# A change to a kernel

A Trainium2 kernel in Tile. Each change is traced through the code before it is run; then its result is given, and at the end why.

## The inputs

From the reference program:

~~~python
D_MODEL = 1024
BATCH = 1
SEQ = 256
DEPTH = 2
DEC_BATCH = 1
DEC_SEQ = 256
PAST_LEN = 128
DN_HEADS = 4
DN_DK = 128
DN_DV = 128
DN_QK_W = DN_HEADS * DN_DK
DN_WIDTH = DN_HEADS * DN_DV
CONV_K = 5
CHUNK = 64
DA_HEADS = 4
DA_DQK = 64
DA_DV = 2 * DA_DQK
DA_QK_W = DA_HEADS * 2 * DA_DQK
DA_WIDTH = DA_HEADS * DA_DV
Q_BLOCK = 128
D_FF = 2816
N_BRANCH = 2
NORM_EPS = 1e-6
SUBLN_EPS = 1e-5
SPLIT_SIZES = (DN_QK_W, DN_QK_W, DN_WIDTH, DN_WIDTH, 2 * DN_HEADS, 2 * DN_HEADS,
               DA_QK_W, DA_QK_W, DA_WIDTH, N_BRANCH * D_MODEL)
N_IN = 2 * DN_QK_W + 2 * DN_WIDTH + 4 * DN_HEADS + 2 * DA_QK_W + DA_WIDTH + N_BRANCH * D_MODEL
CONV_CH = 2 * DN_QK_W + DN_WIDTH
kernel_name = 'hybrid_bidir_deltanet_diffattn_encoder'
_drawn_inputs = setup_inputs
def setup_inputs(seed: int = 0) -> dict:
    key = jax.random.key(seed)
    ks = jax.random.split(key, 24)
    f32 = jnp.float32
    nrm = lambda k, shape, scale: jax.random.normal(k, shape, f32) * scale
    gain = lambda k, shape: 1.0 + 0.02 * jax.random.normal(k, shape, f32)
    dt = jnp.exp(jax.random.uniform(ks[9], (DEPTH, 2, DN_HEADS), f32,
                                    minval=math.log(1e-3), maxval=math.log(1e-1)))
    return {
        'x_prompt': nrm(ks[0], (BATCH, SEQ, D_MODEL), 1.0),
        'x_sample': nrm(ks[1], (DEC_BATCH, DEC_SEQ, D_MODEL), 1.0),
        'ffn1_norm': gain(ks[2], (DEPTH, D_MODEL)),
        'ffn1_wg': nrm(ks[3], (DEPTH, D_MODEL, D_FF), D_MODEL ** -0.5),
        'ffn1_wu': nrm(ks[4], (DEPTH, D_MODEL, D_FF), D_MODEL ** -0.5),
        'ffn1_wd': nrm(ks[5], (DEPTH, D_FF, D_MODEL), D_FF ** -0.5),
        'mix_norm': gain(ks[6], (DEPTH, D_MODEL)),
        'w_in': nrm(ks[7], (DEPTH, D_MODEL, N_IN), D_MODEL ** -0.5),
        'conv_w': nrm(ks[8], (DEPTH, CONV_K, CONV_CH), CONV_K ** -0.5),
        'dn_a_log': jnp.log(jax.random.uniform(ks[10], (DEPTH, 2, DN_HEADS), f32, minval=1.0, maxval=16.0)),
        'dn_dt_bias': dt + jnp.log(-jnp.expm1(-dt)),
        'dn_out_norm': gain(ks[11], (DEPTH, DN_DV)),
        'diff_lambda': nrm(ks[12], (DEPTH, 4, DA_DQK), 0.1),
        'diff_subln': gain(ks[13], (DEPTH, DA_DV)),
        'w_branch_dn': nrm(ks[14], (DEPTH, DN_WIDTH, D_MODEL), DN_WIDTH ** -0.5),
        'w_branch_da': nrm(ks[15], (DEPTH, DA_WIDTH, D_MODEL), DA_WIDTH ** -0.5),
        'w_out': nrm(ks[16], (DEPTH, D_MODEL, D_MODEL), D_MODEL ** -0.5),
        'ffn2_norm': gain(ks[17], (DEPTH, D_MODEL)),
        'ffn2_wg': nrm(ks[18], (DEPTH, D_MODEL, D_FF), D_MODEL ** -0.5),
        'ffn2_wu': nrm(ks[19], (DEPTH, D_MODEL, D_FF), D_MODEL ** -0.5),
        'ffn2_wd': nrm(ks[20], (DEPTH, D_FF, D_MODEL), D_FF ** -0.5),
        'final_norm': gain(ks[21], (D_MODEL,)),
    }
def setup_inputs(seed=0):
    import zlib
    import numpy as np
    out = dict(_drawn_inputs(seed))
    spreads = {}
    factors = {'ffn1_norm': 3.953,
     'dn_out_norm': 27.812,
     'diff_subln': 20.99,
     'ffn2_norm': 5.479,
     'final_norm': 7.554,
     'diff_lambda': 3.483}
    for name, (base, spread) in spreads.items():
        noise = np.random.default_rng([zlib.crc32(name.encode()), seed]).standard_normal(out[name].shape)
        drawn = base * np.exp(spread * noise) if base else spread * noise
        out[name] = __import__('jax').numpy.asarray(drawn.astype(out[name].dtype))
    for name, factor in factors.items():
        out[name] = (out[name] * factor).astype(out[name].dtype)
    return out
~~~

## The kernel

This version passes the check below. Parts that the changes do not touch are left out, as marked.

~~~python
import math
from contextlib import ExitStack
import concourse.bass as bass
from concourse import mybir
F32 = mybir.dt.float32
F32R = mybir.dt.float32r
BF16 = mybir.dt.bfloat16
AF = mybir.ActivationFunctionType
ALU = mybir.AluOpType
AX = mybir.AxisListType
PSUM = bass.MemoryType.PSUM
P = 128
D = 1024
NT = 4
TOK = 512
DFF = 2816
DEPTH = 2
H = 4
SCALE_Q = 128 ** -0.5
# ... lines 20 to 25 stand in the diff
    p, f = np.arange(P)[:, None], np.arange(P)[None, :]
    c = np.zeros((P, C_W), np.float32)
    c[:, C_ID:C_ID + P] = p == f
# ... lines 29 to 39 left out
    return c, m.reshape(P, N_MASK * P)
def trunk_kernel(tc, I, O, dbg=None, depth=DEPTH, stop=None):
    nc = tc.nc
# ... lines 43 to 55 stand in the diff
        cnt = [0]
        def nm(s):
            cnt[0] += 1
# ... lines 59 to 64 stand in the diff
            return pd.tile(list(shape), F32, tag=tag, name=nm(tag))
# ... lines 66 to 76 stand in the diff
            for j in range(2):
                x.append(u((P, D)))
                nc.sync.dma_start(x[-1], I[n][0, j * P:(j + 1) * P, :])
        cst = p1.tile([P, C_W], F32, name="cst")
        A.dma_start(cst, I["consts"])
        ident = cst[:, C_ID:C_ID + P]
        triu, tril = cst[:, C_TU:C_TU + P], cst[:, C_TL:C_TL + P]
# ... lines 84 to 92 left out
        pb = bank("n")
# ... lines 94 to 111 left out
        def bc(ap, n=H):
            return ap.rearrange("p (a b) -> p a b", a=1).broadcast_to([P, n, ap.shape[1]])
# ... lines 114 to 122 left out
        V.tensor_reduce(lsum, lprod, axis=AX.X, op=ALU.add)
# ... lines 124 to 126 left out
        lam = p1.tile([P, 2], F32, name="lam")
        subln = p1.tile([P, 2], F32, name="subln")
        dng = p1.tile([P, 2], F32, name="dng")
        V.tensor_tensor(lam, lsum[:, :, 0], lsum[:, :, 1], op=ALU.subtract)
        for l in range(DEPTH):
# ... lines 132 to 143 stand in the diff
            if dst is None:
                hi = pw.tile(shp, F32R, tag="whi", name=nm("wh"))
# ... lines 146 to 153 stand in the diff
            return [split(rv[:, :, j:j + step]) for j in range(0, n, step)]
        def proj(ps, w, xT, c0=0, c1=TOK, m0=0):
            (wh, wl), (xh, xl) = w, xT
            n = wh.shape[1]
            o, m = ps[:, c0:c1], slice(m0, m0 + P)
            for k in range(n):
                T.matmul(o, wh[:, k, m], xh[:, k, c0:c1], start=k == 0, stop=False)
                T.matmul(o, wh[:, k, m], xl[:, k, c0:c1], start=False, stop=False)
                T.matmul(o, wl[:, k, m], xh[:, k, c0:c1], start=False, stop=k == n - 1)
# ... lines 163 to 173 left out
        def norm_T(g, gain, xT):
# ... lines 175 to 183 left out
            dst = slice(g * 256, g * 256 + 256)
            for kk in range(0, 8, 2):
                ps = bank("n", (P, 2, 256))
                for k in (0, 1):
                    for j in range(2):
                        q, c = divmod(kk + k, 4)
                        T.transpose(ps[:, k, j * P:(j + 1) * P], xn[j][q][:, c * P:(c + 1) * P], ident)
                for k in (0, 1):
                    gk = gain[:, kk + k:kk + k + 1]
                    A.activation(xh[:, kk + k, dst], ps[:, k, :], AF.Copy, scale=gk)
                    V.scalar_tensor_tensor(xl[:, kk + k, dst], ps[:, k, :], gk, xh[:, kk + k, dst].bitcast(F32),
                                           op0=ALU.mult, op1=ALU.subtract)
# ... lines 196 to 202 stand in the diff
                T.matmul(ps, sh[:, a], wl, start=False, stop=False)
                T.matmul(ps, sl[:, a], wh, start=False, stop=k == nk - 1)
            def evac(ps, t, d):
# ... lines 206 to 219 stand in the diff
                            keep += two
                        elif k + 2 < nk:
                            for kk, wk in two:
                                for t in range(NT):
                                    one(ps[t], t, kk, wk)
                        else:
                            for t in range(NT):
                                for kk, wk in two:
                                    one(ps[t], t, kk, wk)
                                evac(ps[t], t, d)
                if keep:
                    for g in range(2):
                        for t in (2 * g, 2 * g + 1):
                            for kk, wk in keep:
                                one(ps[t], t, kk, wk)
                            evac(ps[t], t, d)
                        after(g)
        def ffn(wg, wu, wd, xT, after):
            def gate(pg, pu_, f, hh, hl):
                s = tmp()
                A.activation(s, pg, AF.Silu)
                V.tensor_tensor(s, s, pu_, op=ALU.mult)
                h = hh[f // 2][:, f % 2, :]
                A.copy(h, s)
                V.tensor_tensor(hl[f // 2][:, f % 2, :], s, h.bitcast(F32), op=ALU.subtract)
# ... lines 245 to 252 stand in the diff
                        bs = [bank_alt() for _ in range(4)]
                        for g in range(2):
                            for b, w in zip(bs, (gs[0], us[0], gs[1], us[1])):
                                proj(b, w, xT, g * 256, g * 256 + 256)
                        for j in range(2):
                            gate(bs[2 * j], bs[2 * j + 1], f + j, hh, hl)
                    else:
                        for j in range(2):
                            pg, pu_ = bank_alt(), bank_alt()
                            proj(pg, gs[j], xT)
                            proj(pu_, us[j], xT)
# ... lines 264 to 270 stand in the diff
            xs = []
            for t in range(NT):
                s = pdr.tile([P, D], F32, tag=f"xs{t}", name=nm("xs"))
# ... lines 274 to 325 stand in the diff
            b2 = lambda ap: ap.rearrange("p (o t) h -> p o t h", o=1).broadcast_to([P, 2, NT, H])
            tb = small("tb", S)
            ua = small("ua", S)
            for d in range(2):
                A.activation(tb[:, d], pba[:, :, d * H:d * H + H], AF.Tanh, scale=0.5)
                V.tensor_tensor(ua[:, d], pba[:, :, 8 + d * H:8 + d * H + H],
# ... lines 332 to 368 left out
            cl = small("cl", S)
            cv = small("cv", S)
# ... lines 371 to 375 left out
            egc = small("egc", S)
            A.activation(egc, ngc, AF.Exp, scale=-1.0)
            kdc = small("kdc", S)
            V.tensor_tensor(flat(kdc), pg[:, 2:4, :], flat(ngc), op=ALU.add)
# ... lines 380 to 397 stand in the diff
                    E = []
                    for d in range(2):
                        rows = bank("n", (P, H, P))
                        for h in range(H):
                            T.matmul(rows[:, h, :], gl[:, d, t, h:h + 1].broadcast_to([P, P]), (triu, tril)[d],
                                     start=True, stop=True)
                        e = dtmp("E")
                        for h in range(H):
# ... lines 406 to 421 stand in the diff
                    pk = bank("d", (P, H, P))
# ... lines 423 to 430 stand in the diff
                    G_.tensor_tensor(gi, s["G"][:, c], bc(msk[:, 6, :]), op=ALU.mult)
                    G_.tensor_tensor(gi, gi, bc(ident), op=ALU.add)
                    n_, m_ = bank("n", (P, H, P)), bank("n", (P, H, P))
                    for h in range(H):
                        T.matmul(n_[:, h, :], gi[:, h, :], ident, start=h == 0, stop=False, skip_group_check=True)
# ... lines 436 to 441 stand in the diff
                        G_.tensor_tensor(gm, s["G"][:, c], bc(msk[:, 6 + lev, :]), op=ALU.mult)
                        V.tensor_tensor(r, nn[c], bc(msk[:, lev - 1, :]), op=ALU.mult)
                        V.tensor_tensor(sm, mm[c], bc(msk[:, lev - 1, :]), op=ALU.mult)
                        pp = bank("d", (P, H, P))
# ... lines 446 to 535 stand in the diff
                        V.scalar_tensor_tensor(s_.rearrange("p a b -> p (a b)"), dist, -SLOPES[h],
                                               ps.rearrange("p a b -> p (a b)"), op0=ALU.mult, op1=ALU.add)
                        mx = small("mx", (2,), 2)
                        V.tensor_reduce(mx, s_, axis=AX.X, op=ALU.max)
                        V.tensor_scalar(mx, mx, -1.0, None, op0=ALU.mult)
                        z_ = small("zz", (2,), 4)
# ... lines 542 to 626 stand in the diff
                hi, lo = [], []
                for h0 in (0, 2):
                    a, b = u(dt=F32R), u(dt=F32R)
                    for g in range(2):
                        c = slice(g * 256, g * 256 + 256)
                        A.copy(a[:, :, c], o[g][:, h0:h0 + 2, :])
                        V.tensor_tensor(b[:, :, c], o[g][:, h0:h0 + 2, :], a[:, :, c].bitcast(F32), op=ALU.subtract)
# ... lines 634 to 636 left out
            oda = parts(aq)
            odn = parts(yq)
            mh, ml = [], []
            def branch(ps, wk, o, m0):
                (wh, wl), (oh, ol), m = wk, o, slice(m0, m0 + P)
                for k in range(H):
                    h_, l_ = oh[k // 2][:, k % 2, :], ol[k // 2][:, k % 2, :]
                    T.matmul(ps, wh[:, k, m], h_, start=k == 0, stop=False)
                    T.matmul(ps, wh[:, k, m], l_, start=False, stop=False)
                    T.matmul(ps, wl[:, k, m], h_, start=False, stop=k == H - 1)
            for m0 in range(0, 8, 2):
# ... lines 648 to 655 stand in the diff
                    branch(b1, wda[(m0 % 4) // 2], oda, j * P)
                    branch(b2_, wdn[(m0 % 4) // 2], odn, j * P)
                    t0, t2 = tmp(), tmp()
                    A.activation(t0, b0, AF.Tanh, scale=0.5)
                    V.scalar_tensor_tensor(t2, t1[m0 // 2][:, j, :], 1.0, b1, op0=ALU.add, op1=ALU.mult)
                    V.scalar_tensor_tensor(t0, t0, 1.0, b2_, op0=ALU.add, op1=ALU.mult)
                    V.tensor_tensor(t0, t0, t2, op=ALU.add)
                    A.copy(mh[-1][:, j, :], t0)
                    V.tensor_tensor(ml[-1][:, j, :], t0, mh[-1][:, j, :].bitcast(F32), op=ALU.subtract)
# ... lines 665 to 679 stand in the diff
                V.tensor_scalar(r, r, 32.0, None, op0=ALU.mult)
# ... lines 681 to 687 stand in the diff
            def to_norm(which, ll):
                def f(g):
                    if g == 0:
                        nxt.append(new_xT())
# ... lines 692 to 697 left out
            xT = nxt[-1]
# ... lines 699 to 701 left out
def kernel(**inputs):
# ... lines 703 to 705 left out
    from concourse.bass_utils import run_bass_kernel_spmd
    nc = bacc.Bacc("TRN2", target_bir_lowering=False, num_devices=1)
    arrays = {f"in_{n}_dram": np.ascontiguousarray(inputs[n]) for n in _INS}
    arrays["in_consts_dram"], arrays["in_masks_dram"] = shape_consts()
# ... lines 710 to 716 stand in the diff
~~~

## The check

Each version is built for the chip and then run in the instruction-level simulator with its race detector on. The run must end, and the outputs must be finite and agree with the reference within bounds. A version can fail by a data race, a semaphore race, a deadlock, NaN or inf, wrong values, a read of memory that it has not written, or a refusal by the build. The simulator fills memory that was never written with NaN and refuses most reads of bytes that still belong to an earlier tile. Tile gives a tile its slot at its first write; tiles of one tag take their slots in the order in which the code first writes them, while other ready work may be reordered; a deadlock over slots is found when the kernel is built.

## Change 1, to the kernel above

~~~diff
--- before.py
+++ after.py
@@ -20,6 +20,7 @@
 C_ID, C_TU, C_TL, C_E = 0, 128, 256, 384
 C_W = C_E + 512
 N_MASK = 15
+AHEAD = 1500
 SLOPES = [2.0 ** (-2.0 * (h + 1)) for h in range(H)]
 def shape_consts():
     import numpy as np
@@ -43,13 +44,15 @@
     with ExitStack() as st:
         pool = lambda name, bufs, **k: st.enter_context(tc.tile_pool(name=name, bufs=bufs, **k))
         p1 = pool("p1", 1)
-        pu = pool("pu", 20)
+        pu = pool("pu", 14)
+        pv_ = pool("pv", 6)
         pr = pool("pr", 2)
         pw = pool("pw", 4)
         pt = pool("pt", 4)
         pd = pool("pd", 2)
         psm = pool("psm", 1)
-        psf = pool("psf", 2, space=PSUM)
+        psf = pool("psf", 1, space=PSUM)
+        psx = pool("psx", 1, space=PSUM)
         psd = pool("psd", 2, space=PSUM)
         psn = pool("psn", 4, space=PSUM)
         pdr = pool("pdr", 1, space=bass.MemoryType.DRAM)
@@ -59,6 +62,8 @@
             return f"{s}{cnt[0]}"
         def u(shape=(P, 2, TOK), dt=F32):
             return pu.tile(list(shape), dt, tag="u", name=nm("u"))
+        def uv(shape=(P, 2, TOK), dt=F32):
+            return pv_.tile(list(shape), dt, tag="v", name=nm("v"))
         def tmp(shape=(P, TOK)):
             return pt.tile(list(shape), F32, tag="t", name=nm("t"))
         def dtmp(tag, shape=(P, H, P)):
@@ -66,11 +71,11 @@
         def small(tag, shape, bufs=1):
             return psm.tile([P] + list(shape), F32, tag=tag, name=nm(tag), bufs=bufs)
         def bank(k, shape=(P, TOK)):
-            return {"f": psf, "d": psd, "n": psn}[k].tile(list(shape), F32, tag="b", name=nm("ps"))
+            return {"f": psf, "a": psx, "d": psd, "n": psn}[k].tile(list(shape), F32, tag="b", name=nm("ps"))
         alt = [0]
-        def bank_alt(seq="nfnd"):
+        def bank_alt(seq="nfndnand", shape=(P, TOK)):
             alt[0] += 1
-            return bank(seq[alt[0] % len(seq)])
+            return bank(seq[alt[0] % len(seq)], shape)
         V, A, G_, T = nc.vector, nc.scalar, nc.gpsimd, nc.tensor
         x = []
         for n in ("x_prompt", "x_sample"):
@@ -132,12 +137,15 @@
             li = 0.8 - 0.6 * math.exp(-0.3 * l)
             V.tensor_scalar(lam[:, l:l + 1], lam[:, l:l + 1], li, None, op0=ALU.add)
             V.tensor_scalar(subln[:, l:l + 1], pcol[:, 0, 50 + l:51 + l], 1.0 - li, None, op0=ALU.mult)
+        nlam = p1.tile([P, 2], F32, name="nlam")
+        V.tensor_scalar(nlam, lam, -1.0, None, op0=ALU.mult)
         V.tensor_scalar(dng, pcol[:, 0, 48:50], 0.5, None, op0=ALU.mult)
         def wraw(src):
             k, n = src.shape[0] // P, src.shape[1]
             r = pr.tile([P, 2048], F32, tag="raw", name=nm("raw"))
             v = r[:, :k * n].rearrange("p (k n) -> p k n", k=k)
-            nc.sync.dma_start(v, src.rearrange("(k p) n -> p k n", p=P))
+            with tc.high_priority(offset=AHEAD):
+                nc.sync.dma_start(v, src.rearrange("(k p) n -> p k n", p=P))
             return v
         def split(rv, dst=None):
             shp = list(rv.shape)
@@ -146,8 +154,9 @@
                 lo = pw.tile(shp, F32R, tag="wlo", name=nm("wl"))
             else:
                 hi, lo = dst
-            A.copy(hi, rv)
-            V.tensor_tensor(lo, rv, hi.bitcast(F32), op=ALU.subtract)
+            with tc.high_priority(offset=AHEAD):
+                A.copy(hi, rv)
+                V.tensor_tensor(lo, rv, hi.bitcast(F32), op=ALU.subtract)
             return hi, lo
         def wcols(w, c0, n=256, step=P):
             rv = wraw(w[:, c0:c0 + n])
@@ -196,7 +205,7 @@
         def new_xT():
             return (p1.tile([P, 8, TOK], F32R, tag="xth", name=nm("xth")),
                     p1.tile([P, 8, TOK], F32R, tag="xtl", name=nm("xtl")))
-        def rowproj(src, w, nk, scale, after=None, tail=8):
+        def rowproj(src, w, nk, scale, after=None, tail=8, hold=None):
             def one(ps, t, k, wk):
                 (sh, sl), (wh, wl), a = src(k), wk, slice(t * P, (t + 1) * P)
                 T.matmul(ps, sh[:, a], wh, start=k == 0, stop=False)
@@ -206,14 +215,14 @@
                 dst = x[t][:, d * TOK:(d + 1) * TOK]
                 V.scalar_tensor_tensor(dst, ps, scale, dst, op0=ALU.mult, op1=ALU.add)
             for d in range(2):
-                ps = [bank(b) for b in ("nnnn" if d == 0 else "ffdd")]
+                ps = [bank(b) for b in ("nnnn" if d == 0 else "ddfa")]
                 keep = []
                 for k0 in range(0, nk, 4):
                     n = min(4, nk - k0)
                     rv = wraw(w[k0 * P:(k0 + n) * P, d * TOK:(d + 1) * TOK])
                     for k in range(k0, k0 + n, 2):
                         held = after is not None and d == 1 and k >= nk - tail
-                        dst = (u((P, 2, TOK), F32R), u((P, 2, TOK), F32R)) if held and k < nk - 2 else None
+                        dst = (hold(dt=F32R), hold(dt=F32R)) if held and k < nk - 2 else None
                         hi, lo = split(rv[:, k - k0:k - k0 + 2, :], dst)
                         two = [(k + j, (hi[:, j, :], lo[:, j, :])) for j in range(2)]
                         if held:
@@ -245,8 +254,9 @@
             for f0, f1 in ((0, 12), (12, 22)):
                 hh, hl = [], []
                 for f in range(0, f1 - f0, 2):
-                    hh.append(u(dt=F32R))
-                    hl.append(u(dt=F32R))
+                    mem = u if f < 10 else uv
+                    hh.append(mem(dt=F32R))
+                    hl.append(mem(dt=F32R))
                     gs = wcols(wg, (f0 + f) * P)
                     us = wcols(wu, (f0 + f) * P)
                     if f0 + f == 0:
@@ -264,7 +274,7 @@
                             gate(pg, pu_, f + j, hh, hl)
                 def src(k, hh=hh, hl=hl):
                     return hh[k // 2][:, k % 2, :], hl[k // 2][:, k % 2, :]
-                rowproj(src, wd[f0 * P:f1 * P, :], f1 - f0, 0.5, after if f1 == 22 else None)
+                rowproj(src, wd[f0 * P:f1 * P, :], f1 - f0, 0.5, after if f1 == 22 else None, hold=uv)
         def mixer(l, xT, after):
             w = I["w_in"][l]
             gt = lambda: [u((P, H, 256)) for _ in range(2)]
@@ -274,52 +284,57 @@
                 G_.dma_start(s, x[t])
                 xs.append(s)
             yk, yq, yv = gt(), gt(), gt()
-            vtok = [u() for _ in range(2)]
             def conv(ps, ch, dst, h):
                 tap = lambda t: pcol[:, 1, l * 60 + t * 12 + ch:l * 60 + t * 12 + ch + 1]
-                a = tmp()
+                q, a = dtmp("RS"[h % 2], (P, TOK)), dtmp("PM"[h % 2], (P, TOK))
+                A.copy(q, ps)
                 A.activation(a, ps, AF.Copy, scale=tap(2))
-                a3, p3 = a.rearrange("p (g t) -> p g t", g=2), ps.rearrange("p (g t) -> p g t", g=2)
+                a3, p3 = a.rearrange("p (g t) -> p g t", g=2), q.rearrange("p (g t) -> p g t", g=2)
                 for t in (0, 1, 3, 4):
                     s = t - 2
                     o = a3[:, :, max(0, -s):256 - max(0, s)]
                     V.scalar_tensor_tensor(o, p3[:, :, max(0, s):256 + min(0, s)], tap(t), o, op0=ALU.mult, op1=ALU.add)
-                th = tmp()
-                A.activation(th, a, AF.Tanh, scale=0.5)
+                A.activation(q, a, AF.Tanh, scale=0.5)
                 for g in range(2):
                     c = slice(g * 256, g * 256 + 256)
-                    V.scalar_tensor_tensor(dst[g][:, h, :], th[:, c], 1.0, a[:, c], op0=ALU.add, op1=ALU.mult)
+                    V.scalar_tensor_tensor(dst[g][:, h, :], q[:, c], 1.0, a[:, c], op0=ALU.add, op1=ALU.mult)
             pss = bank("d", (P, 2, NT, H))
             def sumsq(y, h, which):
-                sq = tmp()
+                sq = dtmp("E", (P, TOK))
                 for g in range(2):
                     G_.tensor_tensor(sq[:, g * 256:g * 256 + 256], y[g][:, h, :], y[g][:, h, :], op=ALU.mult)
                 for t in range(NT):
                     T.matmul(pss[:, which, t, h:h + 1], sq[:, t * P:(t + 1) * P], ones, start=True, stop=True)
-            ws = wcols(w, 512) + wcols(w, 768)
-            bs = [bank(b) for b in "nnff"]
-            for g in range(2):
-                for b, wk in zip(bs, ws):
-                    proj(b, wk, xT, g * 256, g * 256 + 256)
-            for h in range(H):
-                conv(bs[h], 4 + h, yk, h)
-                sumsq(yk, h, 0)
-            for y, c0, ch0 in ((yq, 0, 0), (yv, 1024, 8)):
+            for n, (y, c0, ch0) in enumerate(((yk, 512, 4), (yq, 0, 0), (yv, 1024, 8))):
+                if n == 0:
+                    ws = wcols(w, c0) + wcols(w, c0 + 256)
+                    bs = [bank("n") for _ in range(4)]
+                    for g in range(2):
+                        for b, wk in zip(bs, ws):
+                            proj(b, wk, xT, g * 256, g * 256 + 256)
                 for h0 in (0, 2):
-                    for j, wk in enumerate(wcols(w, c0 + h0 * P)):
-                        b = bank_alt("nf")
-                        proj(b, wk, xT)
+                    if n:
+                        ws = wcols(w, c0 + h0 * P)
+                    for j in range(2):
+                        if n:
+                            b = bank_alt("nnfa")
+                            proj(b, ws[j], xT)
+                        else:
+                            b = bs[h0 + j]
                         conv(b, ch0 + h0 + j, y, h0 + j)
-                        if y is yq:
-                            sumsq(yq, h0 + j, 1)
+                        if n < 2:
+                            sumsq(y, h0 + j, n)
             (bh, bl), = wcols(w, 2048, 16, 16)
+            bb = bank("n")
+            for k in range(8):
+                T.matmul(bb[:16, :], bh[:, k, :], xT[0][:, k, :], start=k == 0, stop=False)
+                T.matmul(bb[:16, :], bh[:, k, :], xT[1][:, k, :], start=False, stop=False)
+                T.matmul(bb[:16, :], bl[:, k, :], xT[0][:, k, :], start=False, stop=k == 7)
+            bs_ = dtmp("C", (P, TOK))
+            A.copy(bs_[:16, :], bb[:16, :])
             pba = bank("n", (P, NT, 16))
             for t in range(NT):
-                a = slice(t * P, (t + 1) * P)
-                for k in range(8):
-                    T.matmul(pba[:, t, :], xT[0][:, k, a], bh[:, k, :], start=k == 0, stop=False)
-                    T.matmul(pba[:, t, :], xT[0][:, k, a], bl[:, k, :], start=False, stop=False)
-                    T.matmul(pba[:, t, :], xT[1][:, k, a], bh[:, k, :], start=False, stop=k == 7)
+                T.transpose(pba[:, t, :], bs_[:16, t * P:(t + 1) * P], ident[:16, :16])
             S = (2, NT, H)
             pv = lambda ap: ap.rearrange("p t (d h) -> p t d h", d=2)
             tv = lambda ap: ap.rearrange("p d t h -> p t d h")
@@ -380,18 +395,24 @@
             A.activation(kdc, kdc, AF.Exp)
             nck = small("nck", S)
             V.scalar_tensor_tensor(nck, cl, -1.0, egc, op0=ALU.mult, op1=ALU.mult)
+            def bch1(c):
+                return c.rearrange("p (h o) -> p h o", o=1).broadcast_to([P, H, P])
             def bch(c, d, t):
                 return c[:, d, t, :].rearrange("p (h o) -> p h o", o=1).broadcast_to([P, H, P])
+            vt = []
             for t in range(NT):
                 g, c = divmod(t, 2)
-                pb = bank("d", (P, H, P))
-                for h in range(H):
-                    T.transpose(pb[:, h, :], yv[g][:, h, c * P:(c + 1) * P], ident)
-                A.copy(vtok[g][:, c, :].rearrange("p (h e) -> p h e", h=H), pb)
-            four = lambda ap: ap.rearrange("p (h e) -> p h e", h=H)
-            def dn_setup(g):
-                s = dict(G=u((P, 2, H, P)), af=u((P, 2, H, P)), ab=u((P, 2, H, P)), kd=u((P, 2, H, P)),
-                         nf=u((P, 2, H, P)), nb=u((P, 2, H, P)))
+                vt.append(yv[g][:, :, c * P:(c + 1) * P])
+            def dn_values(g):
+                for c in range(2):
+                    pb = bank("d", (P, H, P))
+                    for h in range(H):
+                        T.transpose(pb[:, h, :], vt[2 * g + c][:, h, :], ident)
+                    A.copy(vt[2 * g + c], pb)
+                    yield 0.3
+            def dn_setup(g, s):
+                for n in ("G", "af", "ab", "kd"):
+                    s[n] = uv((P, 2, H, P))
                 for c in range(2):
                     t = 2 * g + c
                     tok = slice(c * P, (c + 1) * P)
@@ -406,16 +427,20 @@
                             A.activation(e[:, h, :], rows[:, h, :], AF.Abs, bias=ngc[:, d, t, h:h + 1])
                         A.activation(e, e, AF.Exp, scale=-1.0)
                         E.append(e)
-                    kk, kq = bank("d", (P, H, P)), bank("d", (P, H, P))
+                        yield 0.9
+                    kk, kq = bank("n", (P, H, P)), bank("n", (P, H, P))
                     for h in range(H):
                         T.matmul(kk[:, h, :], yk[g][:, h, tok], yk[g][:, h, tok], start=True, stop=True)
+                    yield 0.9
                     for h in range(H):
                         T.matmul(kq[:, h, :], yk[g][:, h, tok], yq[g][:, h, tok], start=True, stop=True)
+                    yield 0.9
                     for d, (incl, strict, a) in enumerate(((triu, slow, s["af"]), (tril, supp, s["ab"]))):
                         e, a = E[d], a[:, c]
                         G_.tensor_tensor(a, e, bc(incl), op=ALU.mult)
-                        G_.tensor_tensor(e, e, bc(strict), op=ALU.mult)
-                        G_.tensor_tensor(e, e, bch(cl, d, t), op=ALU.mult)
+                        for h in range(H):
+                            V.scalar_tensor_tensor(e[:, h, :], e[:, h, :], cl[:, d, t, h:h + 1], strict,
+                                                   op0=ALU.mult, op1=ALU.mult)
                         V.tensor_tensor(a, a, kq, op=ALU.mult)
                     G_.tensor_tensor(E[0], E[0], E[1], op=ALU.add)
                     V.tensor_tensor(s["G"][:, c], E[0], kk, op=ALU.mult)
@@ -423,8 +448,8 @@
                     for h in range(H):
                         T.transpose(pk[:, h, :], yk[g][:, h, tok], ident)
                     V.tensor_tensor(s["kd"][:, c], pk, bch(kdc, c, t), op=ALU.mult)
-                return s
-            def dn_inv(g, s):
+                    yield 0.4
+            def dn_inverse(g, s):
                 nn, mm = [], []
                 for c in range(2):
                     gi = dtmp("P")
@@ -436,6 +461,7 @@
                     T.matmul(m_, ident, gi, start=True, stop=False, skip_group_check=True)
                     nn.append(n_)
                     mm.append(m_)
+                    yield 1.7
                 for lev in range(1, 7):
                     for c in range(2):
                         gm, r, sm, p_ = dtmp("M"), dtmp("R"), dtmp("S"), dtmp("P")
@@ -446,90 +472,102 @@
                         for h in range(H):
                             T.matmul(pp[:, h, :], gm[:, h, :], r[:, h, :], start=True, stop=True)
                         A.copy(p_, pp)
+                        yield 0.9
                         for h in range(H):
                             T.matmul(nn[c][:, h, :], sm[:, h, :], p_[:, h, :], start=False, stop=lev == 6,
                                      skip_group_check=True)
+                        yield 0.9
                         if lev < 6:
                             for h in range(H):
                                 T.matmul(mm[c][:, h, :], p_[:, h, :], sm[:, h, :], start=False, stop=lev == 5,
                                          skip_group_check=True)
+                            yield 0.9
+                s["nb"] = uv((P, 2, H, P))
                 for c in range(2):
-                    V.tensor_tensor(s["nf"][:, c], nn[c], bc(triu), op=ALU.mult)
                     V.tensor_tensor(s["nb"][:, c], nn[c], bc(tril), op=ALU.mult)
-            def dn_chain(g, s, z):
-                bv2, qs, delta = {}, {}, {}
-                Sd = {}
-                order = ((0, 1), (1, 0))
-                vt = [four(vtok[g][:, c, :]) for c in range(2)]
-                nd = (s["nf"], s["nb"])
+                    V.tensor_tensor(s["G"][:, c], nn[c], bc(triu), op=ALU.mult)
+            def dn_chain(g, s):
+                order, nd = ((0, 1), (1, 0)), (s["G"], s["nb"])
+                vg = vt[2 * g:2 * g + 2]
+                d1 = uv((P, 2, H, P))
+                delta, Sd, bv2 = {}, {}, {}
+                def mm4(lhs, rhs):
+                    pp = bank("d", (P, H, P))
+                    for h in range(H):
+                        T.matmul(pp[:, h, :], lhs[:, h, :], rhs[:, h, :], start=True, stop=True)
+                    return pp
                 for d in range(2):
                     c = order[d][0]
                     bv = dtmp("B")
-                    G_.tensor_tensor(bv, vt[c], bch(cv, d, 2 * g + c), op=ALU.mult)
-                    pp = bank("d", (P, H, P))
-                    for h in range(H):
-                        T.matmul(pp[:, h, :], nd[d][:, c, h, :], bv[:, h, :], start=True, stop=True)
-                    A.copy(s["G"][:, d], pp)
-                    delta[d, c] = s["G"][:, d]
+                    G_.tensor_tensor(bv, vg[c], bch(cv, d, 2 * g + c), op=ALU.mult)
+                    A.copy(d1[:, d], mm4(nd[d][:, c], bv))
+                    delta[d, c] = d1[:, d]
+                    yield 0.9
                 for d in range(2):
                     c, c2 = order[d]
                     bv2[d] = dtmp("B")
-                    G_.tensor_tensor(bv2[d], vt[c2], bch(cv, d, 2 * g + c2), op=ALU.mult)
-                    pp = bank("d", (P, H, P))
-                    for h in range(H):
-                        T.matmul(pp[:, h, :], s["kd"][:, c, h, :], delta[d, c][:, h, :], start=True, stop=True)
+                    G_.tensor_tensor(bv2[d], vg[c2], bch(cv, d, 2 * g + c2), op=ALU.mult)
                     Sd[d] = dtmp("C")
-                    A.copy(Sd[d], pp)
+                    A.copy(Sd[d], mm4(s["kd"][:, c], delta[d, c]))
+                    yield 0.9
                 for d in range(2):
                     c2 = order[d][1]
                     tok, t = slice(c2 * P, (c2 + 1) * P), 2 * g + c2
-                    pp = bank("d", (P, H, P))
-                    for h in range(H):
-                        T.matmul(pp[:, h, :], yk[g][:, h, tok], Sd[d][:, h, :], start=True, stop=True)
+                    pp = mm4(yk[g][:, :, tok], Sd[d])
                     for h in range(H):
                         V.scalar_tensor_tensor(bv2[d][:, h, :], pp[:, h, :], nck[:, d, t, h:h + 1], bv2[d][:, h, :],
                                                op0=ALU.mult, op1=ALU.add)
+                    yield 0.9
                 for d in range(2):
                     c2 = order[d][1]
                     tok, t = slice(c2 * P, (c2 + 1) * P), 2 * g + c2
-                    pp = bank("d", (P, H, P))
-                    for h in range(H):
-                        T.matmul(pp[:, h, :], yq[g][:, h, tok], Sd[d][:, h, :], start=True, stop=True)
-                    V.tensor_tensor(vt[c2], pp, bch(egc, d, t), op=ALU.mult)
+                    V.tensor_tensor(vg[c2], mm4(yq[g][:, :, tok], Sd[d]), bch(egc, d, t), op=ALU.mult)
+                    yield 0.9
                 for d in range(2):
                     c2 = order[d][1]
-                    pp = bank("d", (P, H, P))
-                    for h in range(H):
-                        T.matmul(pp[:, h, :], nd[d][:, c2, h, :], bv2[d][:, h, :], start=True, stop=True)
-                    A.copy(s["kd"][:, d], pp)
+                    A.copy(s["kd"][:, d], mm4(nd[d][:, c2], bv2[d]))
                     delta[d, c2] = s["kd"][:, d]
+                    yield 0.9
                 for c in (1, 0):
                     t = 2 * g + c
                     pp = bank("d", (P, H, P))
                     for h in range(H):
                         T.matmul(pp[:, h, :], s["af"][:, c, h, :], delta[0, c][:, h, :], start=True, stop=False)
                         T.matmul(pp[:, h, :], s["ab"][:, c, h, :], delta[1, c][:, h, :], start=False, stop=True)
-                    V.tensor_tensor(vt[c], vt[c], pp, op=ALU.add)
+                    V.tensor_tensor(vg[c], vg[c], pp, op=ALU.add)
+                    yield 1.7
+                for c in (1, 0):
+                    t = 2 * g + c
                     oss = small("oss", (H,), 2)
                     jk = dtmp("C")
                     for h in range(H):
-                        A.activation(jk[:, h, :], vt[c][:, h, :], AF.Square, accum_out=oss[:, h:h + 1])
+                        A.activation(jk[:, h, :], vg[c][:, h, :], AF.Square, accum_out=oss[:, h:h + 1])
                     V.tensor_tensor(oss, oss, rq2[:, t, :], op=ALU.mult)
                     V.tensor_scalar(oss, oss, 1.0 / P, 1e-6, op0=ALU.mult, op1=ALU.add)
                     orr = rstd_of(oss, "orr")
                     V.tensor_tensor(orr, orr, rqs[:, t, :], op=ALU.mult)
-                    G_.tensor_tensor(vt[c], vt[c], orr.rearrange("p (h o) -> p h o", o=1).broadcast_to([P, H, P]), op=ALU.mult)
+                    G_.tensor_tensor(vg[c], vg[c], bch1(orr), op=ALU.mult)
                     pp = bank("d", (P, H, P))
                     for h in range(H):
-                        T.transpose(pp[:, h, :], vt[c][:, h, :], ident)
+                        T.transpose(pp[:, h, :], vg[c][:, h, :], ident)
                     tok = slice(c * P, (c + 1) * P)
                     V.scalar_tensor_tensor(yq[g][:, :, tok], pp, dng[:, l:l + 1], z[g][:, :, tok], op0=ALU.mult, op1=ALU.mult)
-            def attn(g, aq, ak, av):
+                    yield 0.4
+            def dn_stream():
+                for g in range(2):
+                    s = {}
+                    yield from dn_values(g)
+                    yield from dn_setup(g, s)
+                    yield from dn_inverse(g, s)
+                    yield from dn_chain(g, s)
+            def attn(g):
+                four = lambda ap: ap.rearrange("p (h e) -> p h e", h=H)
+                rz = small("rz", (2, H), 2)
                 for h in range(H):
                     sc, zz = [], []
                     for m in range(2):
                         r = slice(m * 64, m * 64 + 64)
-                        ps = bank("f", (P, 2, 256))
+                        ps = bank("a", (P, 2, 256))
                         for qt in range(2):
                             T.matmul(ps[:, qt, :], aq[g][r, h, qt * P:(qt + 1) * P], ak[g][r, h, :], start=True, stop=True)
                         s_ = tmp((P, 2, 256))
@@ -542,85 +580,107 @@
                         for qt in range(2):
                             A.activation(s_[:, qt, :], s_[:, qt, :], AF.Exp, bias=mx[:, qt:qt + 1],
                                          accum_out=z_[:, qt:qt + 1])
-                        V.reciprocal(z_, z_)
                         sc.append(s_)
                         zz.append(z_)
-                    V.tensor_tensor(zz[1], zz[1], lam[:, l:l + 1].broadcast_to([P, 2]), op=ALU.mult)
+                        yield 0.9
+                    V.reciprocal(rz[:, :, h], zz[0])
+                    V.reciprocal(zz[1], zz[1])
+                    V.tensor_tensor(zz[1], zz[1], zz[0], op=ALU.mult)
+                    V.tensor_tensor(zz[1], zz[1], nlam[:, l:l + 1].broadcast_to([P, 2]), op=ALU.mult)
                     at = tmp((P, 2, 256))
                     for qt in range(2):
-                        G_.tensor_scalar(sc[1][:, qt, :], sc[1][:, qt, :], zz[1][:, qt:qt + 1], None, op0=ALU.mult)
-                        V.scalar_tensor_tensor(sc[0][:, qt, :], sc[0][:, qt, :], zz[0][:, qt:qt + 1], sc[1][:, qt, :],
-                                               op0=ALU.mult, op1=ALU.subtract)
-                    pat = bank("f", (P, 2, 256))
+                        V.scalar_tensor_tensor(sc[0][:, qt, :], sc[1][:, qt, :], zz[1][:, qt:qt + 1], sc[0][:, qt, :],
+                                               op0=ALU.mult, op1=ALU.add)
+                    pat = bank("a", (P, 2, 256))
                     for qt in range(2):
                         for kt in range(2):
                             T.transpose(pat[:, kt, qt * P:(qt + 1) * P], sc[0][:, qt, kt * P:(kt + 1) * P], ident)
                     A.copy(at, pat)
-                    po_ = bank("f", (P, 2, P))
+                    yield 0.4
+                    po_ = bank("a", (P, 2, P))
                     for qt in range(2):
                         for kt in range(2):
                             T.matmul(po_[:, qt, :], at[:, kt, qt * P:(qt + 1) * P], av[g][:, kt, h * P:(h + 1) * P],
                                      start=kt == 0, stop=kt == 1)
                     A.copy(av[g][:, :, h * P:(h + 1) * P], po_)
+                    yield 0.9
                 for qt in range(2):
                     o4 = four(av[g][:, qt, :])
                     oss = small("ass", (H,), 2)
                     jk = tmp((P, H, P))
                     for h in range(H):
                         A.activation(jk[:, h, :], o4[:, h, :], AF.Square, accum_out=oss[:, h:h + 1])
+                    for _ in range(2):
+                        V.tensor_tensor(oss, oss, rz[:, qt, :], op=ALU.mult)
                     V.tensor_scalar(oss, oss, 1.0 / P, 1e-5, op0=ALU.mult, op1=ALU.add)
                     orr = rstd_of(oss, "arr")
-                    G_.tensor_tensor(o4, o4, orr.rearrange("p (h o) -> p h o", o=1).broadcast_to([P, H, P]), op=ALU.mult)
-                    pp = bank("f", (P, H, P))
+                    V.tensor_tensor(orr, orr, rz[:, qt, :], op=ALU.mult)
+                    G_.tensor_tensor(o4, o4, bch1(orr), op=ALU.mult)
+                    pp = bank("a", (P, H, P))
                     for h in range(H):
                         T.transpose(pp[:, h, :], o4[:, h, :], ident)
                     A.activation(aq[g][:, :, qt * P:(qt + 1) * P], pp, AF.Copy, scale=subln[:, l:l + 1])
-            dA = dn_setup(0)
-            dn_inv(0, dA)
-            aq, ak = gt(), gt()
+                    yield 0.4
+            z, aq, ak = gt(), gt(), gt()
             av = [u() for _ in range(2)]
-            for dst, c0, sc in ((aq, 2064, 0.125), (ak, 2576, 1.0)):
+            def fill_stream():
                 for h0 in (0, 2):
-                    for j, wk in enumerate(wcols(w, c0 + h0 * P)):
+                    for j, wk in enumerate(wcols(w, 1536 + h0 * P)):
                         b = bank("f")
                         proj(b, wk, xT)
                         for g in range(2):
-                            A.activation(dst[g][:, h0 + j, :], b[:, g * 256:g * 256 + 256], AF.Copy, scale=sc)
-            for n in range(2):
-                rv = wraw(w[:, 3088 + n * 256:3344 + n * 256])
-                for j in range(2):
-                    wh, wl = split(rv[:, :, j * P:(j + 1) * P])
-                    b = bank("f", (P, NT, P))
-                    for t in range(NT):
-                        a = slice(t * P, (t + 1) * P)
-                        for k in range(8):
-                            T.matmul(b[:, t, :], xT[0][:, k, a], wh[:, k, :], start=k == 0, stop=False)
-                            T.matmul(b[:, t, :], xT[0][:, k, a], wl[:, k, :], start=False, stop=False)
-                            T.matmul(b[:, t, :], xT[1][:, k, a], wh[:, k, :], start=False, stop=k == 7)
-                    cs = slice(n * 256 + j * P, n * 256 + (j + 1) * P)
+                            c = slice(g * 256, g * 256 + 256)
+                            A.activation(z[g][:, h0 + j, :], b[:, c], AF.Tanh, scale=0.5)
+                            V.scalar_tensor_tensor(z[g][:, h0 + j, :], z[g][:, h0 + j, :], 1.0, b[:, c],
+                                                   op0=ALU.add, op1=ALU.mult)
+                        yield 5.2
+                for dst, c0, sc in ((aq, 2064, 0.125), (ak, 2576, 1.0)):
+                    for h0 in (0, 2):
+                        for j, wk in enumerate(wcols(w, c0 + h0 * P)):
+                            b = bank("f")
+                            proj(b, wk, xT)
+                            for g in range(2):
+                                A.activation(dst[g][:, h0 + j, :], b[:, g * 256:g * 256 + 256], AF.Copy, scale=sc)
+                            yield 5.2
+                for n in range(2):
+                    rv = wraw(w[:, 3088 + n * 256:3344 + n * 256])
+                    ws = [split(rv[:, 4 * j:4 * j + 4, :]) for j in range(2)]
                     for g in range(2):
-                        A.copy(av[g][:, :, cs], b[:, 2 * g:2 * g + 2, :])
-            z = gt()
-            for h0 in (0, 2):
-                for j, wk in enumerate(wcols(w, 1536 + h0 * P)):
-                    b = bank("f")
-                    proj(b, wk, xT)
-                    th = tmp()
-                    A.activation(th, b, AF.Tanh, scale=0.5)
-                    for g in range(2):
-                        c = slice(g * 256, g * 256 + 256)
-                        V.scalar_tensor_tensor(z[g][:, h0 + j, :], th[:, c], 1.0, b[:, c], op0=ALU.add, op1=ALU.mult)
-            dn_chain(0, dA, z)
-            dB = dn_setup(1)
-            dn_inv(1, dB)
-            attn(0, aq, ak, av)
-            attn(1, aq, ak, av)
-            dn_chain(1, dB, z)
+                        b = bank("f", (P, 2, 256))
+                        for c in range(2):
+                            a = slice((2 * g + c) * P, (2 * g + c + 1) * P)
+                            for k in range(8):
+                                wh, wl = ws[k // 4][0][:, k % 4, :], ws[k // 4][1][:, k % 4, :]
+                                T.matmul(b[:, c, :], xT[0][:, k, a], wh, start=k == 0, stop=False)
+                                T.matmul(b[:, c, :], xT[0][:, k, a], wl, start=False, stop=False)
+                                T.matmul(b[:, c, :], xT[1][:, k, a], wh, start=False, stop=k == 7)
+                        A.copy(av[g][:, :, n * 256:n * 256 + 256], b)
+                        yield 5.2
+                yield from attn(0)
+                yield from attn(1)
+            a, b = dn_stream(), fill_stream()
+            da = db = 0.0
+            TA, TB = 100.0, 109.0
+            while a or b:
+                if a and (not b or da / TA <= db / TB):
+                    c = next(a, None)
+                    if c is None:
+                        a = None
+                    else:
+                        da += c
+                else:
+                    c = next(b, None)
+                    if c is None:
+                        b = None
+                    else:
+                        db += c
+            if dbg is not None:
+                dbg.append((da, db))
             t1 = []
             for m0 in range(0, 8, 2):
                 t1.append(u())
                 for j, wk in enumerate(wcols(w, 3600 + D + m0 * P)):
-                    b = bank("f")
+                    b = bank_alt("fnna")
                     proj(b, wk, xT)
                     A.activation(t1[-1][:, j, :], b, AF.Tanh, scale=0.5)
             def parts(o):
@@ -648,8 +708,9 @@
                 if m0 % 4 == 0:
                     wda = wcols(I["w_branch_da"][l], m0 * P, 512, 256)
                     wdn = wcols(I["w_branch_dn"][l], m0 * P, 512, 256)
-                mh.append(u(dt=F32R))
-                ml.append(u(dt=F32R))
+                mem = uv if m0 < 6 else u
+                mh.append(mem(dt=F32R))
+                ml.append(mem(dt=F32R))
                 for j, wk in enumerate(wcols(w, 3600 + m0 * P)):
                     b0, b1, b2_ = bank_alt("nnfd"), bank_alt("nnfd"), bank_alt("nnfd")
                     proj(b0, wk, xT)
@@ -665,15 +726,17 @@
             for t in range(NT):
                 x[t] = u((P, D))
                 G_.dma_start(x[t], xs[t])
-            rowproj(lambda k: (mh[k // 2][:, k % 2, :], ml[k // 2][:, k % 2, :]), I["w_out"][l], 8, 0.5, after, tail=8)
+            rowproj(lambda k: (mh[k // 2][:, k % 2, :], ml[k // 2][:, k % 2, :]), I["w_out"][l], 8, 0.5, after, hold=u)
         xT = new_xT()
         for g in range(2):
             norm_T(g, gaincol(0, 0), xT)
         fin = {}
         def final(g):
             if "w" not in fin:
-                fin["w"] = u((P, D))
-                G_.dma_start(fin["w"], I["final_norm"].rearrange("(a d) -> a d", a=1).broadcast_to([P, D]))
+                fin["w"] = [dtmp("B", (P, TOK)) for _ in range(2)]
+                for q in range(2):
+                    G_.dma_start(fin["w"][q], I["final_norm"][q * TOK:(q + 1) * TOK].rearrange("(a d) -> a d", a=1)
+                                 .broadcast_to([P, TOK]))
             for j in range(2):
                 t = 2 * g + j
                 r = norm_rows(x[t])
@@ -681,7 +744,7 @@
                 for q in range(2):
                     y = tmp()
                     c = slice(q * TOK, (q + 1) * TOK)
-                    V.scalar_tensor_tensor(y, x[t][:, c], r, fin["w"][:, c], op0=ALU.mult, op1=ALU.mult)
+                    V.scalar_tensor_tensor(y, x[t][:, c], r, fin["w"][q], op0=ALU.mult, op1=ALU.mult)
                     nc.sync.dma_start(O[g][0, j * P:(j + 1) * P, c], y)
         for l in range(depth):
             nxt = []
@@ -710,7 +773,7 @@
     I = {k[3:-5]: nc.dram_tensor(k, a.shape, mybir.dt.from_np(a.dtype), kind="ExternalInput").ap()
          for k, a in arrays.items()}
     O = [nc.dram_tensor(f"out_{i}_dram", (1, 256, D), F32, kind="ExternalOutput").ap() for i in range(2)]
-    with tile.TileContext(nc) as tc:
+    with tile.TileContext(nc, schedule_with_timeline_sim=True) as tc:
         trunk_kernel(tc, I, O)
     r = run_bass_kernel_spmd(nc, [arrays], core_ids=[0])
     return tuple(r.results[0][f"out_{i}_dram"] for i in range(2))
~~~

### Trace

1. The diff, hunk by hunk:
 - `AHEAD`: a constant.
 - Pools: tag "u" goes from 20 to 14 slots; "v" appears with 6; `psf` goes from 2 banks to 1; `psx` ("a") gets 1; `psd` 2 and `psn` 4 stay.
 - `bank`, `bank_alt`: key "a", a new default sequence, a shape.
 - `nlam`: minus lambda, in `p1`.
 - `wraw`, `split`: higher priority for weight loads and splits.
 - `rowproj`: banks "ddfa" for d=1; held weights from `hold`.
 - `ffn`: the sixth pair of `hh`/`hl` from "v".
 - `conv`, `sumsq`: scratch from the `pd` tags R, S, P, M, E; a PSUM copy `q`.
 - `pba`: computed as 16 rows, then transposed.
 - Delta-net: `vtok` removed, values transposed inside `yv`; generators; state in "v".
 - `attn`: normalisation deferred through `rz`; banks "a".
 - `fill_stream` and the merge loop; `t1` through `bank_alt("fnna")`.
 - Branch loop: `mh`/`ml` from "v" for m0<6.
 - `final`: gain in two dtmp("B") halves; timeline scheduling.

2. PSUM total: psf 1 + psx 1 + psd 2 + psn 4 = 8 banks, which is all of PSUM. SBUF: 14 + 6 = 20 slots of 4 KiB, as before, and `nlam` adds a few bytes. Space is unchanged in substance.

3. Does "u" fit in 14? In `ffn`, x holds 4 and five pairs hold 10: 14. In the mixer `yk,yq,yv` take 6, `z,aq,ak` 6 and `av` 2: 14, once the old x is released by `G_.dma_start(s, x[t])` and its other readers. At `parts`: t1 4 + aq 2 + yq 2 + oda 4 = 12; aq is then dead, so odn brings it to 14. The end of the mixer holds new x 4 + mh/ml 2 + hold 6 = 12. It fits.

4. Does "v" fit in 6? `dn_setup` takes G, af, ab, kd (4), `s["nb"]` is the fifth, `d1` the sixth. The second g waits for the first chain, which needs nothing from g=1. `mh`/`ml` for m0=0,2,4 take 6. In `ffn` two for f=10 and then six holds for k=2,4,6 of the second half; the first two are read only by the first half. It fits.

5. Numbers. `attn` forms e0 + e1·(−λ·z0/z1), leaving out the factor 1/z0. `oss` is multiplied by `rz` twice and `orr` once, so the factor returns exactly where RMS needs it. `rz[:, :, h]` is written for every h before `rz[:, qt, :]` is read. The value projection picks `ws[k // 4]` and `k % 4`, agreeing with `rv[:, 4 * j:4 * j + 4, :]`. `dn_values` writes `vt` only after four transposes have read it. The `pba` transpose has 16 partitions in and `ident[:16, :16]`, giving 128×16. Values hold.

6. New operands. `q` in `conv` is SBUF, filled by `A.copy(q, ps)` before VectorE reads it. GpSimd touches no PSUM in the new lines, respecting the Trainium skill's PSUM page, which bars GpSimd from PSUM. In the value projection, c=1's start clears the bank's bits, but c=0's group has already stopped, so its data stays.

7. Weight slots in the branch loop. `pw` has 4 slots per tag. At m0=0, `wda = wcols(..., 512, 256)` gives two tiles and `wdn` two more: 4 "whi". Then `wcols(w, 3600 + m0 * P)` wants tiles 5 and 6. `wda[1]`, `wdn[1]` live until m0=2, so tile 5 can start only when `wda[0]` or `wdn[0]` is released. Each is read by the branches of both j=0 and j=1. In plain code order the first `proj(b0, ...)` precedes them, so progress needs reordering: the branches must run ahead of `proj(b0)`. The old code has this need too. How does it get through?

8. The bank phase. `bank_alt` calls before this loop: `ffn` 11×4 = 44; convolutions 8; new t1 8 (formerly none). All are multiples of 4, as are the 24 of this loop and later ffn calls. So `alt[0]` is 0 mod 4 and the next index is 1. With "nnfd" the six banks are b0=n, b1=f, b2=d for j=0, then b0'=n, b1'=n, b2'=f for j=1.

9. Old version at that phase. b0 waits for tile 5. b1=f and b2=d need only `wda[0]`, `wdn[0]` and oda/odn, so they run. b1'=n cannot be written before b0 and b0', since one tag is first written in code order. b2'=f follows b1=f, and takes the second `psf` bank. Then both readers of `wdn[0]` are done, its slot goes to tile 5, `proj(b0)` runs, tile 5 is freed and tile 6 takes it. So the old kernel passes by means of two "f" banks.

10. New version. `psf = pool("psf", 1, space=PSUM)`. b1 takes the only "f" bank; b2' needs that same bank, so b1 must be drained first. The drain is `V.scalar_tensor_tensor(t2, t1[m0 // 2][:, j, :], 1.0, b1, ...)`. Can it run early? It reads t1 and b1, both ready, but it first-writes `t2`, of tag "t". Before it in code order `A.activation(t0, b0, AF.Tanh, scale=0.5)` first-writes `t0` of the same tag, and that reads b0. So `t2` comes after `t0`, and `t0` after `proj(b0)`.

11. The ring: tile 5 waits for `wdn[0]` or `wda[0]`; `wdn[0]` waits for the j=1 branch into b2'; b2' waits for the "f" bank held by b1; b1 waits for `t2`; `t2` for `t0`; `t0` for b0; b0 for tile 5. The other exit, `wda[0]`, waits for b1'=n, which comes after b0=n in `psn`. Both exits close. Does the raised priority open one? `split` under `tc.high_priority` still needs a slot; priority makes none. Does "a" help? The sequence here stays "nnfd", without it.

12. Other places. `fill_stream` alone uses "f", then `attn` alone uses "a", while `dn_inverse` holds all four "n" and uses "d"; nothing in the fill needs "n". `rowproj` "ddfa" takes 2+1+1 banks, each available. In t1, "fnna" writes and drains each bank in turn with no pending partner. These give no ring.

13. Weighing: arithmetic, shapes and SBUF slots hold up. The one fault found is the slot ring at m0=0 of the first layer, made by halving `psf` while six weight tiles share four slots. It does not depend on timing, given code order within a tag. The forecast is a deadlock over slots, reported at build. The remaining doubt is whether the builder's ordering leaves another way out.

Verdict before the run: it deadlocks (chance of passing: 14 in 100).

### Result

The version deadlocked.

~~~text
DeadlockException: Deadlock detected!
Tile wh919_5747 (needed by I-5749, InstTensorCopy from kernel.py::158) is waiting for a slot of tag 'whi' of pool 'pw' (bufs=4); all of that tag's slots are held by wh907_5725, wh909_5729, wh912_5735, wh914_5739.
Tile raw950_6003 (needed by I-6004, InstDMACopy from kernel.py::148) is waiting for a slot of tag 'raw' of pool 'pr' (bufs=2); all of that tag's slots are held by raw918_5745, raw935_5875.
Tile ps930_5816 (needed by I-5853, InstMatmult from kernel.py::704) is waiting for a slot of tag 'b' of pool 'psf' (bufs=1); all of that tag's slots are held by ps924_5756.
If the tiles on a line above must be live at the same time, raise bufs= for their tag or give some of them another tag.
  line 776, in kernel: with tile.TileContext(nc, schedule_with_timeline_sim=True) as tc:
~~~

## Trying a fix

Step 11's ring: wh919 is tile 5; wh907, wh909, wh912, wh914 are `wda` and `wdn`; ps930 is b2', shut out by b1, ps924. raw950 queues behind. The repair must fit each pass into four weight slots; 256 branch columns per pass do, whatever the banks.

~~~diff
--- before.py
+++ after.py
@@ -706,7 +706,6 @@
                     T.matmul(ps, wl[:, k, m], h_, start=False, stop=k == H - 1)
             for m0 in range(0, 8, 2):
-                if m0 % 4 == 0:
-                    wda = wcols(I["w_branch_da"][l], m0 * P, 512, 256)
-                    wdn = wcols(I["w_branch_dn"][l], m0 * P, 512, 256)
+                wda = wcols(I["w_branch_da"][l], m0 * P, 256, 256)[0]
+                wdn = wcols(I["w_branch_dn"][l], m0 * P, 256, 256)[0]
                 mem = uv if m0 < 6 else u
                 mh.append(mem(dt=F32R))
@@ -715,6 +714,6 @@
                     b0, b1, b2_ = bank_alt("nnfd"), bank_alt("nnfd"), bank_alt("nnfd")
                     proj(b0, wk, xT)
-                    branch(b1, wda[(m0 % 4) // 2], oda, j * P)
-                    branch(b2_, wdn[(m0 % 4) // 2], odn, j * P)
+                    branch(b1, wda, oda, j * P)
+                    branch(b2_, wdn, odn, j * P)
                     t0, t2 = tmp(), tmp()
                     A.activation(t0, b0, AF.Tanh, scale=0.5)
~~~

Each pass now needs one `wda`, one `wdn` and two gate tiles: four per tag, so plain code order can finish, with at most three banks live per j. Columns m0*P to m0*P+255 match the old halves, and the tile shape (128, 4, 256) stays. The `bank_alt` phase is unchanged. By count, "u" peaks at 14 in this loop. The remaining risk is a fault past this loop that the deadlock hid, or a numeric or race fault that no run has yet reached. Chance of passing: 84 in 100.

The patched version passed the check.

The pass confirms that the ring at m0=0 is gone and that no later fault hid behind it; the patched version was not run on a chip. The patch cures the fault. It gives up the 512-column branch load: each becomes two of 256 columns, and no branch half is held ready for the next m0. "The repair must fit each pass into four weight slots" is too strong: a free bank for the second `b2_` also opens the ring.

## Why change 1 failed

The rule is the builder's: tiles of one tag get their slots in the order in which the code first writes them, and a slot comes free only after its tile's last use. Before the change two `psf` banks protected the loop: its overcommitted weight tag could be relieved only by branches run ahead of their gate projection, and both "f" groups found a bank. `psf = pool("psf", 1, space=PSUM)` took that away. With four weight tiles per pass, plain code order suffices.

On a chip. The build stops while the instructions are being ordered, so no program exists and nothing reaches a chip.

The trace in hindsight. Steps 7 to 11 decided it, and the message bears them out tile by tile. It settles the doubt of step 13 whether the ordering leaves another way out, and the question in step 11 about priority. The wait for a "raw" slot, which the trace did not foresee, is a consequence: raw tiles stay held while the gate weights cannot be split. The failing build computed no values, so it did not test step 5, and its message names no "u" or "v" tile; the pass of the patched version agrees with the slot counts and numbers of steps 3 to 6, and with step 12, which found no ring elsewhere.

To carry over. When a change cuts the banks of a PSUM tag, look for loops where more weight tiles are wanted than their tag has slots and later groups must run early to free one, and check that those groups do not need the same bank twice before it is drained.
